# Two-layer encoder with differential attention, Fourier mixing and gated feed-forward

A Trainium2 kernel in Tile, and a series of changes to it. Each change is traced through the code, then its result is given.

The kernel normalises eight 128-row tiles of a 1024 by 1024 input and keeps their transpose on chip as a high and a low float32r part, `hTh` and `hTl`, so that `mm3` forms a precise product from three matmuls. Each of two layers projects queries, keys, values and a Fourier branch, and runs 64 attention blocks in a software pipeline whose steps also advance generators for the remaining projections, the Fourier branch and the output projection. The feed-forward part then builds most of its products from seven block products and closes with a layer norm. Tiles come from tagged pools with a fixed number of slots, and the recorded accesses of each tile order the engines and DMAs. `tc.issue_after` adds ordering edges on the tensor engine so that background work does not run ahead of the attention blocks.

## The inputs

The reference program's inputs, by name, type and shape:

~~~text
x: float32 [1, 1024, 1024]
ln_in_g: float32 [1024]
ln_in_b: float32 [1024]
w_in: float32 [2, 1024, 2048]
lam_params: float32 [2, 4, 32]
subln_g: float32 [2, 64]
w_f: float32 [2, 4, 128, 128]
b_f: float32 [2, 512]
w_o: float32 [2, 1024, 1024]
ln1_g: float32 [2, 1024]
ln1_b: float32 [2, 1024]
w_gu: float32 [2, 1024, 5632]
w_down: float32 [2, 2816, 1024]
ln2_g: float32 [2, 1024]
ln2_b: float32 [2, 1024]
~~~

## The kernel

This version passes the check below. Parts that the changes do not touch are left out, as marked.

~~~python
import itertools
import math
from contextlib import ExitStack, nullcontext
import numpy as np
import concourse.bass as bass
import concourse.tile as tile
from concourse import mybir
from concourse.masks import make_identity
from concourse._compat import with_exitstack
F32 = mybir.dt.float32
F16 = mybir.dt.float16
F32R = mybir.dt.float32r
AF = mybir.ActivationFunctionType
ALU = mybir.AluOpType
AX = mybir.AxisListType
P = 128
S = 1024
D = 1024
DEPTH = 2
NT = S // P
ND = D // P
ATT = 512
NH = 8
HD = 32
VD = 64
NG = 4
DFF = 2816
NF = DFF // P
QW = 2
TILES = [4, 5, 6, 7, 0, 1, 2, 3]
HOLD = 5
PRE = 4, 3
OFF = [(5, 4), (5, 4), (5, 4), (4, 3)]
GROUPS = [1] + [2] * 9 + [3]
FIRST, LAST = GROUPS[0], NF - GROUPS[-1]
UNITS1 = [0, 0, 1, 2, 1, 2, 2, 0, 2, 2, 2, 2, 0, 0]
UNITS = [2] * 14
LAG = 3
LASTU = [2] * 14 + [0] * 7
EA, EB = False, True
PLAN = {("3", 0): ["L2"], ("3", 1): ["R2"],
# ... lines 42 to 47 left out
AHEAD = {("3", i) for i in range(4)}
LOOK = 4
ALPHA = (2.0 * DEPTH) ** 0.25
EPS = 1e-5
LAM_INIT = [0.8 - 0.6 * math.exp(-0.3 * l) for l in range(DEPTH)]
BIG = 3.0e38
def f32(t):
    return t.bitcast(F32)
@with_exitstack
def encoder(ctx: ExitStack, tc: tile.TileContext, x, ln_in_g, ln_in_b, w_in, lam_params, subln_g,
            w_f, b_f, w_o, ln1_g, ln1_b, w_gu, w_down, ln2_g, ln2_b, dist_c, dft_c, grp_c, qsc_c, out):
    nc = tc.nc
    sb = ctx.enter_context(tc.tile_pool(name="sb", bufs=1))
    ps = ctx.enter_context(tc.tile_pool(name="ps", bufs=1, space=bass.MemoryType.PSUM))
    dr = ctx.enter_context(tc.tile_pool(name="dr", bufs=1, space=bass.MemoryType.DRAM))
    BUFS = {"v": 8, "stk": 4, "stq": 4, "aT": 6, "E": 6, "raw": 4, "w": 2, "st": 2, "su": 2, "on": 3, "dist": 1, "ot": 1}
    cnt = [0]
    def nm(s):
        cnt[0] += 1
        return f"{s}_{cnt[0]}"
    swap = [0]
    def blk(tag, shape=(P, 1024), dt=F32):
        if tag == "s":
            swap[0] ^= 1
            tag = ("su", "st")[swap[0]]
        return sb.tile(list(shape), dt, tag=tag, name=nm(tag), bufs=BUFS[tag])
    def small(shape, tag, bufs, dt=F32):
        return sb.tile(list(shape), dt, tag=tag, name=nm(tag), bufs=bufs)
    alt = [0]
    def bank(tag=None):
        if tag is None:
            alt[0] ^= 1
            tag = ("mm", "tr")[alt[0]]
        return ps.tile([P, 512], F32, tag=tag, name=nm(tag), bufs=2)
    def dbank():
        return ps.tile([P, 1024], F32, tag="S", name=nm("S"), bufs=2)
    def load(o, i):
        nc.sync.dma_start(out=o, in_=i)
    ident = sb.tile([P, P], F32, tag="ident", name="ident")
    make_identity(nc, ident)
    zero = sb.tile([P, 2], F32, tag="zero", name="zero")
    nc.gpsimd.memset(zero, 0.0)
    for shape, tag in (([P, 2, 6], "bst"), ([P, 4], "bmv")):
        nc.gpsimd.memset(small(shape, tag, 4), 0.0)
    mhalf = sb.tile([P, 1], F32, tag="mhalf", name="mhalf")
    nc.gpsimd.memset(mhalf, -0.5)
    qsc = sb.tile([P, NH // 2], F32, tag="qsc", name="qsc")
    load(qsc, qsc_c)
    bfT = sb.tile([P, DEPTH, NG], F32, tag="bfT", name="bfT")
    subg = sb.tile([P, DEPTH], F32, tag="subg", name="subg")
    nlam = sb.tile([P, DEPTH], F32, tag="nlam", name="nlam")
    lams = sb.tile([P, DEPTH, 2], F32, tag="lams", name="lams")
    hTh = sb.tile([P, ND, S], F32R, tag="hTh", name="hTh")
    hTl = sb.tile([P, ND, S], F32R, tag="hTl", name="hTl")
    h_dram = dr.tile([NT, P, D], F32, tag="h_dram", name="h_dram")
    u_dram = dr.tile([NG, P, S], F32, tag="u_dram", name="u_dram")
    a_dram = dr.tile([NH, P, ATT], F32, tag="a_dram", name="a_dram")
    def split(hi, lo, src, hi_eng, lo_eng):
        if hi_eng is nc.scalar:
            nc.scalar.copy(hi, src)
        else:
            hi_eng.tensor_copy(out=hi, in_=src)
        lo_eng.tensor_tensor(out=lo, in0=src, in1=f32(hi), op=ALU.subtract)
    def mm3(o, ah, al, bh, bl, start, stop, more=False):
        nc.tensor.matmul(o, ah, bh, start=start, stop=False, skip_group_check=more)
        nc.tensor.matmul(o, ah, bl, start=False, stop=False, skip_group_check=more)
        return nc.tensor.matmul(o, al, bh, start=False, stop=stop, skip_group_check=more)
    def load_params():
        lamp = blk("raw", (P, DEPTH, 4 * HD))
        lamm = blk("raw", (P, DEPTH, 2, HD))
        for l in range(DEPTH):
            load(bfT[:, l, :], b_f[l].rearrange("(g p) -> p g", p=P))
            for half in range(2):
                load(subg[half * VD:(half + 1) * VD, l:l + 1], subln_g[l].rearrange("(d o) -> d o", o=1))
            load(lamp[:, l, :], lam_params[l].rearrange("a d -> (a d)").partition_broadcast(P))
        lv = lamp.rearrange("p l (a b d) -> p l a b d", a=2, b=2)
        for l in range(DEPTH):
            nc.vector.tensor_tensor(out=lamm[:, l], in0=lv[:, l, :, 0, :], in1=lv[:, l, :, 1, :], op=ALU.mult)
            nc.vector.tensor_reduce(out=lams[:, l, :], in_=lamm[:, l], op=ALU.add, axis=AX.X)
            nc.scalar.activation(lams[:, l, :], lams[:, l, :], AF.Exp)
            nc.vector.tensor_tensor(out=nlam[:, l:l + 1], in0=lams[:, l, 1:2], in1=lams[:, l, 0:1], op=ALU.subtract)
            nc.vector.tensor_scalar_add(nlam[:, l:l + 1], nlam[:, l:l + 1], -LAM_INIT[l])
            nc.vector.tensor_scalar_mul(subg[:, l:l + 1], subg[:, l:l + 1], math.sqrt(VD) * (1.0 - LAM_INIT[l]))
    def load_dist(act=False):
        dist = blk("dist", (P, 2048), F16)
        for c in range(4):
            t = blk("raw", (P, 480))
            load(t, dist_c[:, c * 480:(c + 1) * 480])
            if act:
                nc.scalar.copy(dist[:, c * 480:(c + 1) * 480], t)
            else:
                nc.vector.tensor_copy(out=dist[:, c * 480:(c + 1) * 480], in_=t)
        return dist
    def load_ln(g, b):
        t = [blk("E"), blk("E")]
        load(t[0], g.partition_broadcast(P))
        load(t[1], b.partition_broadcast(P))
        return t
    def layer_norm(r, gb, eng=None, store=None):
        st = small([P, 2, 6], "bst", 4)
        for k in range(2):
            nc.vector.bn_stats(out=st[:, k, :], in_=r[:, k * 512:(k + 1) * 512])
        mv = small([P, 4], "bmv", 4)
        nc.vector.bn_aggr(out=mv[:, 0:2], in_=st)
        rs, nmr = mv[:, 2:3], mv[:, 3:4]
        nc.vector.tensor_scalar_add(rs, mv[:, 1:2], EPS)
        nc.gpsimd.tensor_tensor(out=rs, in0=rs, in1=mhalf, op=ALU.pow)
        nc.vector.tensor_scalar(out=nmr, in0=mv[:, 0:1], scalar1=rs, scalar2=-1.0, op0=ALU.mult, op1=ALU.mult)
        for c in [slice(0, D)] if store is None else [slice(0, D // 2), slice(D // 2, D)]:
            nc.scalar.activation(r[:, c], r[:, c], AF.Identity, bias=nmr, scale=rs)
            nc.vector.tensor_tensor(out=r[:, c], in0=r[:, c], in1=gb[0][:, c], op=ALU.mult)
            (eng or nc.gpsimd).tensor_tensor(out=r[:, c], in0=r[:, c], in1=gb[1][:, c], op=ALU.add)
            if store is not None:
                load(store[:, c], r[:, c])
    def transpose_in(r, i):
        for half in range(2):
            pt = bank("tr").rearrange("p (a b) -> p a b", a=4)
            for j in range(4):
                c = (half * 4 + j) * P
                nc.tensor.transpose(pt[:, j, :], r[:, c:c + P], ident)
            hi = hTh[:, half * 4:half * 4 + 4, i * P:(i + 1) * P]
            lo = hTl[:, half * 4:half * 4 + 4, i * P:(i + 1) * P]
            split(hi, lo, pt, nc.scalar, nc.vector)
    VH = 256
    def load_v(l):
        ts = []
        for k in range(4):
            t = blk("E", (P, 2, 2, VH), F32R)
            raw = blk("raw", (P, 2, VH))
            load(raw, w_in[l, k * 256:(k + 1) * 256, 2 * ATT:2 * ATT + VH].rearrange("(a p) c -> p a c", p=P))
            split(t[:, 0], t[:, 1], raw, nc.scalar, nc.vector if k % 2 and l == 0 else nc.gpsimd)
            ts.append(t)
        return ts
    def proj_v(i, ws):
        o = bank('mm')[:, 0:VH]
        sl = slice(i * P, (i + 1) * P)
        for dt in range(ND):
            w = ws[dt // 2]
            mm3(o, hTh[:, dt, sl], hTl[:, dt, sl], w[:, 0, dt % 2, :], w[:, 1, dt % 2, :], dt == 0, dt == ND - 1)
        t = blk("v", (P, 4, 4, VD), F32R)
        src = o.rearrange("p (a b d) -> p a b d", a=2, b=2)
        split(t[:, 0:2, 0::3, :], t[:, 0:2, 1:3, :], src, nc.scalar, nc.vector)
        return t
    def load_w128(l, c0, tag="w"):
        wh = blk(tag, (P, ND, P), F32R)
        wl = blk(tag, (P, ND, P), F32R)
        for part in range(2):
            raw = blk("raw", (P, 4, P))
            load(raw, w_in[l, part * 512:part * 512 + 512, c0:c0 + P].rearrange("(a p) c -> p a c", p=P))
            split(wh[:, part * 4:part * 4 + 4, :], wl[:, part * 4:part * 4 + 4, :], raw, nc.scalar, nc.gpsimd)
        return wh, wl
    def proj_t(wh, wl, half, o):
        sl = slice(half * 512, half * 512 + 512)
        for dt in range(ND):
            anchor[1] = mm3(o, wh[:, dt, :], wl[:, dt, :], hTh[:, dt, sl], hTl[:, dt, sl], dt == 0, dt == ND - 1)
            if dt < ND - 1:
                yield
    def proj_qk(l, pair, stacks):
        srcs = []
        parts = [(qk, half) for qk in range(2) for half in range(2)]
        if pair == 0:
            parts = [(qk, half) for half in ((1, 0) if l else (0, 1)) for qk in range(2)]
        ready = {}
        for n, (qk, half) in enumerate(parts):
            if qk not in ready:
                wh, wl = load_w128(l, qk * ATT + pair * P, "aT" if pair == 0 and qk else "w")
                ready[qk] = wh, wl, blk("s", (P, S), F32R), blk("s", (P, S), F32R)
            wh, wl, hi, lo = ready[qk]
            o = bank("mm")
            sl = slice(half * 512, half * 512 + 512)
            yield from proj_t(wh, wl, half, o)
            if qk == 0:
                sc = qsc[:, pair:pair + 1]
                nc.scalar.activation(hi[:, sl], o, AF.Copy, scale=sc)
                nc.vector.scalar_tensor_tensor(out=lo[:, sl], in0=o, scalar=sc, in1=f32(hi[:, sl]),
                                               op0=ALU.mult, op1=ALU.subtract)
            else:
                split(hi[:, sl], lo[:, sl], o, nc.scalar, nc.vector)
            if n < 3:
                yield "part"
        for qk in range(2):
            wh, wl, hi, lo = ready[qk]
            srcs.append((hi, hi, lo, lo) if qk == 0 else (hi, lo, hi, lo))
        for c in range(4):
            for qk in range(2):
                t = blk(("stk", "stq")[qk], (P, S), F32R)
                for j in range(4):
                    load(f32(t[j * HD:(j + 1) * HD, :]), f32(srcs[qk][j][c * HD:(c + 1) * HD, :]))
                stacks[qk].append(t)
        yield
    def proj_vt(l, pair, vs):
        wh, wl = load_w128(l, 2 * ATT + pair * P)
        for half in range(2):
            o = bank("mm")
            yield from proj_t(wh, wl, half, o)
            t = blk("raw", (P, 512))
            nc.scalar.copy(t, o)
            yield
            pt = bank("mm").rearrange("p (a b d) -> p a b d", a=4, b=2)
            for j in range(4):
                nc.tensor.transpose(pt[:, j], t[:, j * P:(j + 1) * P], ident)
            for j in range(4):
                v = vs[half * 4 + j]
                split(v[:, pair, 0::3, :], v[:, pair, 1:3, :], pt[:, j], nc.scalar, nc.vector)
    def proj_u(l, g):
        wh, wl = load_w128(l, 3 * ATT + g * P)
        o = bank("mm")
        yield from proj_t(wh, wl, 0, o)
        um = blk("raw", (P, 512))
        nc.scalar.copy(um, o)
        yield
        o = bank("mm")
        yield from proj_t(wh, wl, 1, o)
        up = blk("on", (P, 512))
        nc.vector.tensor_tensor(out=up, in0=o, in1=um, op=ALU.add)
        nc.vector.scalar_tensor_tensor(out=um, in0=o, scalar=-1.0, in1=um, op0=ALU.mult, op1=ALU.add)
        yield
        def tt(o, a, b, op):
            nc.gpsimd.tensor_tensor(out=o, in0=a, in1=b, op=op)
        def one(o, a):
            nc.gpsimd.tensor_copy(out=o, in_=a)
        add, sub = ALU.add, ALU.subtract
        f = blk("raw", (P, 512))
        tt(f[:, 1:256], um[:, 1:256], um[:, 257:512][:, ::-1], sub)
        one(f[:, 0:1], um[:, 0:1])
        tt(f[:, 256:511], um[:, 1:256], um[:, 257:512][:, ::-1], add)
        one(f[:, 511:512], um[:, 256:257])
        load(u_dram[g][:, 0:512], f)
        f = um
        tt(f[:, 256:512], up[:, 0:256], up[:, 256:512], add)
        v = up[:, 0:256]
        tt(v, v, up[:, 256:512], sub)
        tt(f[:, 1:128], v[:, 1:128], v[:, 129:256][:, ::-1], sub)
        one(f[:, 0:1], v[:, 0:1])
        tt(f[:, 128:255], v[:, 1:128], v[:, 129:256][:, ::-1], add)
        one(f[:, 255:256], v[:, 128:129])
        load(u_dram[g][:, 512:1024], f)
        yield
    anchor = [None, None]
    def step(gen):
        with tc.issue_after(anchor[0].ins):
            next(gen, None)
    def scores(blk_, c):
        h, qt, stacks = blk_["h"], blk_["qt"], blk_["stacks"]
        qs, ks = stacks[0][(h % 2) * 2 + c], stacks[1][(h % 2) * 2 + c]
        s = dbank()
        for half in range(2):
            anchor[0] = nc.tensor.matmul(s[:, half * 512:half * 512 + 512], qs[:, qt * P:qt * P + P],
                                         ks[:, half * 512:half * 512 + 512], start=True, stop=True)
        blk_["s"].append(s)
    def bias_min(blk_, c):
        h, qt, s = blk_["h"], blk_["qt"], blk_["s"][c]
        mn = small([P, 1], "mn", 8)
        e = blk("E")
        nc.vector.tensor_tensor_reduce(
            out=e, in0=s, in1=blk_["dist"][:, 896 - P * qt:896 - P * qt + S], op0=ALU.add, op1=ALU.min,
            scale=2.0 ** -(h + 1), scalar=BIG, accum_out=mn)
        blk_["mn"].append(mn)
        blk_["e"].append(e)
    def expo(blk_, c):
        if c == 0:
            blk_["z"] = small([P, 2], "z", 8)
        e = blk_["e"][c]
        nc.scalar.activation(e, e, AF.Exp, bias=blk_["mn"][c], scale=-1.0, accum_out=blk_["z"][:, c:c + 1])
    def combine(blk_):
        z, es, n = blk_["z"], blk_["e"], blk_["n"]
        rho = small([P, 1], "rho", 6)
        nc.vector.reciprocal(rho, z[:, 1:2])
        nc.vector.tensor_scalar(out=rho, in0=rho, scalar1=z[:, 0:1], scalar2=nlam[:, blk_["l"]:blk_["l"] + 1],
                                op0=ALU.mult, op1=ALU.mult)
        z2 = blk_["head"]["z2"][:, blk_["qt"]:blk_["qt"] + 1]
        nc.gpsimd.tensor_tensor(out=z2, in0=z[:, 0:1], in1=z[:, 0:1], op=ALU.mult)
# ... lines 320 to 324 left out
    def transpose_a(blk_, kh):
        pt = bank("tr").rearrange("p (a b) -> p a b", a=4)
        for j in range(4):
            c0 = (kh * 4 + j) * P
            anchor[0] = nc.tensor.transpose(pt[:, j, :], blk_["e"][0][:, c0:c0 + P], ident)
        blk_["pt"].append(pt)
    def evac_hi(blk_, kh):
        grp, qq = blk_["grp"], blk_["n"] % QW
        if qq == 0:
            grp["aT"].append([blk("aT", (P, 4, QW * P), F32R) for _ in range(2)])
        nc.scalar.copy(grp["aT"][kh][0][:, :, qq * P:qq * P + P], blk_["pt"][kh])
    def evac_lo(blk_, kh):
        qs = slice((blk_["n"] % QW) * P, (blk_["n"] % QW) * P + P)
        hi, lo = blk_["grp"]["aT"][kh]
        nc.vector.tensor_tensor(out=lo[:, :, qs], in0=blk_["pt"][kh], in1=f32(hi[:, :, qs]), op=ALU.subtract)
    def attn_v(blk_, kh):
        grp, h = blk_["grp"], blk_["h"]
        if kh == 0:
            grp["o"] = bank("mm")
        o = grp["o"][:, :QW * P]
        for kt in range(kh * 4, kh * 4 + 4):
            vt = blk_["vs"][kt].rearrange("p a b d -> p (a b d)")[:, h * P:(h + 1) * P]
            for part in range(2):
                nc.tensor.matmul(o, vt, grp["aT"][kh][part][:, kt % 4, :], start=(kt == 0 and part == 0),
                                 stop=(kt == NT - 1 and part == 1))
    def evac_o(blk_):
        grp = blk_["grp"]
        grp["ot"] = blk_["ot"][:, (blk_["n"] // QW) % 2, :]
        nc.scalar.copy(grp["ot"], grp["o"][:, :QW * P])
    def transpose_o(blk_):
        grp = blk_["grp"]
        grp["po"] = bank("mm").rearrange("p (a b) -> p a b", a=4)
        for qq in range(QW):
            nc.tensor.transpose(grp["po"][:, qq, :], grp["ot"][:, qq * P:qq * P + P], ident)
    def fold_o(blk_):
        pt, hd = blk_["grp"]["po"], blk_["head"]
        if "onat" not in hd:
            full = blk("on", (P, NT + 1, VD))
            hd["full"], hd["onat"] = full, full[:, 1:, :]
            if blk_["h"] == NH - 1:
                nc.gpsimd.memset(full[:, 0, :], 0.0)
        q0 = blk_["qt"] - (QW - 1)
        dst = hd["onat"][:, q0:q0 + QW, :]
        nc.scalar.copy(dst, pt[:, 0:QW, VD:2 * VD])
        nc.vector.tensor_tensor(out=dst, in0=pt[:, 0:QW, 0:VD], in1=dst, op=ALU.add)
    def norm_a(hd, q0, n):
        onat = hd["onat"][:, q0:q0 + n, :]
        sq = blk("on", (P, n, VD))
        nc.gpsimd.tensor_tensor(out=sq, in0=onat, in1=onat, op=ALU.mult)
        rs = small([P, n], "rs", 2)
        nc.vector.tensor_reduce(out=rs, in_=sq, op=ALU.add, axis=AX.X)
        nc.vector.scalar_tensor_tensor(out=rs, in0=hd["z2"][:, q0:q0 + n], scalar=EPS * VD, in1=rs, op0=ALU.mult,
                                       op1=ALU.add)
        nc.gpsimd.tensor_tensor(out=rs, in0=rs, in1=mhalf.broadcast_to([P, n]), op=ALU.pow)
        nc.gpsimd.tensor_tensor(out=onat, in0=onat, in1=rs.unsqueeze(2).broadcast_to([P, n, VD]), op=ALU.mult)
    def emit_half(l, h, hd, half):
# ... lines 381 to 389 left out
        g = subg[rows, l:l + 1]
        sl = slice(half * 512, half * 512 + 512)
        nc.scalar.activation(hTh[rows, h // 2, sl], pt[rows, :], AF.Copy, scale=g)
        nc.vector.scalar_tensor_tensor(out=hTl[rows, h // 2, sl], in0=pt[rows, :], scalar=g,
                                       in1=f32(hTh[rows, h // 2, sl]), op0=ALU.mult, op1=ALU.subtract)
    def reload(l, pair):
        g = subg[:, l:l + 1]
        for half in range(2):
            t = blk("raw", (P, 4, P))
            for b in range(2):
                src = a_dram[2 * pair + b].rearrange("p (q d) -> p q d", q=NT)
                load(t[:, :, b * VD:b * VD + VD], src[:, half * 4:half * 4 + 4, :])
            pt = bank("tr")
            for j in range(4):
                nc.tensor.transpose(pt[:, j * P:(j + 1) * P], t[:, j, :], ident)
            sl = slice(half * 512, half * 512 + 512)
            nc.scalar.activation(hTh[:, pair, sl], pt, AF.Copy, scale=g)
            nc.vector.scalar_tensor_tensor(out=hTl[:, pair, sl], in0=pt, scalar=g, in1=f32(hTh[:, pair, sl]),
                                           op0=ALU.mult, op1=ALU.subtract)
    def attention(l, vs, dist, first):
        stacks = [first] + [[[], []] for _ in range(3)]
        heads = [{} for _ in range(NH)]
        blocks = []
        ot = blk("ot", (P, 2, QW * P))
        n = 0
        for h in range(NH):
            for qt in range(NT):
                if qt % QW == 0:
                    grp = {"aT": []}
                blocks.append({"l": l, "h": h, "qt": qt, "n": n, "grp": grp, "vs": vs, "stacks": stacks[h // 2],
                               "head": heads[h], "dist": dist, "ot": ot, "s": [], "mn": [], "e": [], "pt": []})
                n += 1
        plan = [[proj_qk(l, 1, stacks[1]), proj_vt(l, 2, vs), proj_u(l, 0)],
                [proj_qk(l, 2, stacks[2]), proj_vt(l, 3, vs), proj_u(l, 1)],
                [proj_qk(l, 3, stacks[3]), proj_u(l, 2), proj_u(l, 3)],
                [fourier(l)]]
        hs = []
        up = Up(l, hs)
        wo = out_proj(l, hs, up)
        late = []
        gen = iter(())
        NB = len(blocks)
        def at(k, odd=False):
            return [blocks[k]] if 0 <= k < NB and (not odd or k % QW == QW - 1) else []
        for t in range(NB + 8):
            if t % 16 == 0:
# ... lines 436 to 439 left out
                if t // 16 == 3:
                    gen = itertools.chain(gen, itertools.takewhile(lambda x: x != "loads", wo))
                if t // 16 == 4:
                    gen = itertools.takewhile(lambda x: x != "late", wo)
            if t < NB and t % NT == 0:
                heads[t // NT]["z2"] = small([P, NT], "z2", 3)
            for b in at(t):
                scores(b, 0)
# ... lines 448 to 451 left out
            for b in at(t):
                bias_min(b, 0)
            for b in at(t - 4, True):
                attn_v(b, 0)
            step(gen)
# ... lines 457 to 496 left out
    def fourier(l):
# ... lines 498 to 505 left out
        load(gt, grp_c.rearrange("p (a c) -> p a c", a=3))
        wf = blk("raw", (P, NG, P))
        load(wf, w_f[l].rearrange("g k d -> k g d"))
        def matrices():
            for j in range(3):
                o = bank("mm")
                nc.tensor.matmul(o, gt[:, j, :], wf.rearrange("p g d -> p (g d)"), start=True, stop=True)
                cs = slice((j % 2) * 512, (j % 2) * 512 + 512)
                split(hTh[:, 2 + j // 2, cs], hTl[:, 2 + j // 2, cs], o, nc.scalar, nc.vector)
                yield
        fold, spec, mids = {}, {}, {}
        def rows(g):
            lh, ll = [blk("s" if g % 2 else "w", (P, 8, P), F32R) for _ in range(2)]
            for half in range(2):
                f = blk("raw", (P, 512))
                load(f, u_dram[g][:, half * 512:half * 512 + 512])
                pt = bank("mm").rearrange("p (a b) -> p a b", a=4)
                for j in range(4):
                    nc.tensor.transpose(pt[:, j, :], f[:, j * P:(j + 1) * P], ident)
                hs_ = slice(half * 4, half * 4 + 4)
                split(lh[:, hs_, :], ll[:, hs_, :], pt, nc.scalar, nc.vector)
                yield
            fold[g] = lh, ll
        def columns(g):
            lh, ll = fold.pop(g)
            def dft(o, terms):
                for n, (k, c0, w) in enumerate(terms):
                    mm3(o, lh[:, k, :], ll[:, k, :], tab[0][:, c0:c0 + w], tab[1][:, c0:c0 + w], n == 0,
                        n == len(terms) - 1)
            fh, fl = blk("s", (P, 2, 512), F32R), blk("s", (P, 2, 512), F32R)
            o = bank("mm")
            dft(o[:, 0:256], [(0, 0, 256), (1, 256, 256)])
            yield
            dft(o[:, 256:512], [(2, 512, 256), (3, 768, 256)])
            split(fh[:, :, 1::2], fl[:, :, 1::2], o.rearrange("p (a b) -> p a b", a=2), nc.scalar, nc.vector)
            yield
            o = bank("mm").rearrange("p (a b c) -> p a b c", a=2, b=2)
            dft(o[:, 0, 0, :], [(4, 1024, 128)])
            dft(o[:, 1, 0, :], [(5, 1152, 128)])
            yield
            dft(o[:, :, 1, :], [(6, 1280, 256), (7, 1536, 256)])
            even = [t.rearrange("p a (c r) -> p a r c", r=4)[:, :, 0::2][:, :, ::-1] for t in (fh, fl)]
            split(even[0], even[1], o, nc.scalar, nc.vector)
            mid = small([P, 2, 2], "mid", 4, F32R)
            for part, t in enumerate((fh, fl)):
                nc.gpsimd.tensor_copy(out=mid[:, part, :], in_=f32(t[:, 1, 0:1]).broadcast_to([P, 2]))
                nc.gpsimd.tensor_copy(out=t[:, 1, 0:1], in_=zero[:, 0:1])
            mids[g] = mid
            spec[g] = fh, fl
            yield
        def mat(g, a, c0):
            return [t[:, a, c0 + g * P:c0 + (g + 1) * P] for t in (hTh, hTl)]
        def evac(g, view, src):
            dh, dl, bias = view(hTh[:, 4 + g, :]), view(hTl[:, 4 + g, :]), bfT[:, l, g:g + 1]
            nc.scalar.activation(dh, src, AF.Identity, bias=bias)
            nc.vector.scalar_tensor_tensor(out=dl, in0=src, scalar=bias, in1=f32(dh), op0=ALU.add, op1=ALU.subtract)
        def channels(g):
            fh, fl = spec.pop(g)
            A = mat(g, 2, 0)
            for rev in range(2):
                B = mat(g, 3, 0) if rev else mat(g, 2, 512)
                ob = bank("mm")
                mm3(ob, A[0], A[1], fh[:, 0, :], fl[:, 0, :], True, False)
                yield
                mm3(ob, B[0], B[1], fh[:, 1, :], fl[:, 1, :], False, True)
                if rev:
                    evac(g, lambda t: t[:, 513:1024][:, ::-1], ob[:, 1:512])
                else:
                    evac(g, lambda t: t[:, 0:512], ob)
                yield
        order = [rows(0), matrices(), columns(0)]
        for g in range(1, NG):
            order += [rows(g), channels(g - 1), columns(g)]
        for part in order + [channels(NG - 1)]:
            yield from part
        o = bank("mm")
        for g in range(NG):
            A = mat(g, 2, 0)
            mm3(o[:, 2 * g:2 * g + 2], A[0], A[1], mids[g][:, 0, :], mids[g][:, 1, :], True, True)
        for g in range(NG):
            evac(g, lambda t: t[:, 512:513], o[:, 2 * g:2 * g + 1])
        yield
    def reloads(l):
        for pair in range(3):
            reload(l, pair)
            yield
    def out_proj(l, hs, up):
        ws = []
        order = [4, 5, 6, 7, 0, 1, 2, 3]
        gb = None
        for n, e in enumerate(order):
            if n == 5:
                yield "loads"
                gb = load_ln(ln1_g[l], ln1_b[l])
            tag = ("stk", "stk", "w", "s", "s", "stq", "stq", "aT")[n]
            wh, wl = blk(tag, (P, 1024), F32R), blk(tag, (P, 1024), F32R)
            for part in range(2):
                raw = blk("raw", (P, 512))
                cs = slice(part * 512, part * 512 + 512)
                load(raw, w_o[l, e * P:(e + 1) * P, cs])
                split(wh[:, cs], wl[:, cs], raw, nc.scalar, nc.gpsimd)
            ws.append((wh, wl))
        def part(i, o, ns):
            sl = slice(i * P, (i + 1) * P)
            for n in ns:
                e = order[n]
                for half in range(2):
                    cs = slice(half * 512, half * 512 + 512)
                    mm3(o[:, cs], hTh[:, e, sl], hTl[:, e, sl], ws[n][0][:, cs], ws[n][1][:, cs], n == 0, n == ND - 1)
                yield
        def close(i, o):
            r = blk("v")
            load(r, h_dram[i])
            nc.vector.scalar_tensor_tensor(out=r, in0=r, scalar=ALPHA, in1=o, op0=ALU.mult, op1=ALU.add)
            layer_norm(r, gb, nc.vector if i >= NT - 2 else None)
            hs.append(r)
            if i == 3:
                up.prepare()
            if i >= 2:
                up.operands(i - 2)
        os = [dbank(), dbank()]
        for i in range(2):
            yield from part(i, os[i], range(NG))
        yield from reloads(l)
        for i in range(2):
            yield from part(i, os[i], range(NG, ND - 1))
        yield "late"
        for i in range(2):
            for _ in part(i, os[i], [ND - 1]):
                pass
            close(i, os[i])
        for i in range(2, NT):
            o = dbank()
            for _ in part(i, o, range(ND)):
                pass
            close(i, o)
        up.operands(NT - 2)
        up.begin()
        for m in ORDER[:2]:
            up.product(0, m, None)
        for i in range(4, NT):
            if i == NT - 1:
                up.operands(i)
            up.sums(i, ((7, T1, T1),))
    H = 512
    T0, T1 = slice(0, H), slice(H, 2 * H)
    K0, K1 = slice(0, 4), slice(4, 8)
    ORDER = [2, 4, 5, 3, 6, 1, 7]
    LEFT = {1: ("00", "11", ALU.add), 2: ("01", "11", ALU.add), 3: ("00", None, None), 4: ("11", None, None),
            5: ("00", "10", ALU.add), 6: ("01", "00", ALU.subtract), 7: ("10", "11", ALU.subtract)}
    SUMS = {1: [("g0", 1), ("u1", 1)], 2: [("u0", 1), ("u1", -1)], 3: [("g1", 1), ("u1", 1)],
            4: [("g0", 1), ("u0", 1)], 5: [("g0", -1), ("g1", 1)], 6: [("u1", 1)], 7: [("g0", 1)]}
    class Up:
        def __init__(self, l, hs):
            self.l, self.hs = l, hs
            self.raw, self.left, self.open = {}, {}, set()
        def operand(self, src, hi, lo):
            pt = bank().rearrange("p (a b) -> p a b", a=4)
            for j in range(4):
                nc.tensor.transpose(pt[:, j, :], src[:, j * P:(j + 1) * P], ident)
            split(hi, lo, pt, nc.scalar, nc.vector)
        def prepare(self):
            t = blk("dist", (P, 2, H))
            self.temp, self.wraw = t[:, 0].rearrange("p (a b) -> p a b", a=4), [t[:, 1], blk("ot", (P, H))]
            self.load(0)
            for m in ORDER[:2]:
                self.produce(0, m, "aT")
            names = [(6, "E"), (6, "E"), (1, "aT"), (1, "aT"), (7, "E"), (7, "aT")]
            self.cross = {1: [], 6: [], 7: []}
            for m, tag in names:
                self.cross[m].append([blk(tag, (P, 2, H), F32R) for _ in range(2)])
        def begin(self):
            t = blk("su"), blk("su")
            self.sum = {"g0": t[0][:, T0], "u0": t[0][:, T1], "g1": t[1][:, T0], "u1": t[1][:, T1]}
        def right(self, m, kt):
            if m in self.cross:
                t = self.cross[m][kt // 2]
                return t[0][:, kt % 2, :], t[1][:, kt % 2, :]
            k, c = {2: (kt, T0), 4: (4 + kt, T0), 5: (4 + kt, T1), 3: (kt, T1)}[m]
            return hTh[:, k, c], hTl[:, k, c]
        def operands(self, i):
            r, sl = self.hs[i], slice(i * P, (i + 1) * P)
            first, second = (T0, T1) if i < 4 else (T1, T0)
            kf, ks = (K0, K1) if i < 4 else (K1, K0)
            self.operand(r[:, first], hTh[:, kf, sl], hTl[:, kf, sl])
            t = blk("raw", (P, H))
            nc.gpsimd.tensor_tensor(out=t, in0=r[:, second], in1=r[:, first], op=ALU.subtract)
            self.operand(t, hTh[:, ks, sl], hTl[:, ks, sl])
            if i < 4:
                return
            self.sums(i, ((6, T0, T0), (1, T0, T1)))
# ... lines 697 to 707 left out
        def load(self, j):
            for name, tag in (("01", "on"), ("11", "raw"), ("00", "raw"), ("10", "on")):
                k, c = int(name[0]), int(name[1])
                t = blk(tag, (P, 4, P))
                c0 = c * DFF + j * P
                load(t, w_gu[self.l, k * H:k * H + H, c0:c0 + P].rearrange("(a p) c -> p a c", p=P))
                self.raw[j, name] = t
        def produce(self, j, m, tag="stk"):
            a, b, op = LEFT[m]
            t = blk(tag, (P, 2, 4, P), F32R)
            src = self.raw[j, a]
            if b is not None:
                if m in (2, 5):
                    src = self.temp
                nc.gpsimd.tensor_tensor(out=src, in0=self.raw[j, a], in1=self.raw[j, b], op=op)
            split(t[:, 0], t[:, 1], src, nc.scalar, nc.gpsimd)
            self.left[j, m] = t
# ... lines 725 to 754 left out
        def raws(self):
            q = [blk("stq") for _ in range(4)]
            self.A = [q[0][:, T0], q[1][:, T0], q[2][:, T0], q[3][:, T0], q[3][:, T1]]
            self.B = {"12": q[0][:, T1], "T": q[1][:, T1], "11": q[2][:, T1], "21": self.wraw[0], "22": self.wraw[1]}
        def slot(self, n, name):
            return self.A[(["11", "22", "21", "12", "S"].index(name) - n) % 5]
        def place(self, j, x):
            n, c = (j - FIRST) // 2, (j - FIRST) % 2
            return self.slot(n, str(int(x) + 1) + str(2 - c))
    CHAIN = [("2", "11"), ("1", "11"), ("6", "12"), ("7", "22"), ("4", "21"), ("5", "22"), ("3", "12")]
    def down7(l, hs, up, pairs):
        B = up.B
        def fetch(n, name):
            if n < len(pairs):
                j, c = pairs[n] + 2 - int(name[0]), int(name[1]) - 1
                load(B[name], w_down[l, j * P:(j + 1) * P, c * H:c * H + H])
        def comb(o, a, b, op, eng=None):
            (eng or nc.gpsimd).tensor_tensor(out=o, in0=a, in1=b, op=op)
        add, sub = ALU.add, ALU.subtract
# ... lines 774 to 777 left out
        def left(n, p):
            t = blk("st", (P, 2, H), F32R)
            split(t[:, 0], t[:, 1], up.slot(n, LEFT7[p]), nc.scalar, nc.vector if EA else nc.gpsimd)
            operands[n, p, 0] = t
        def right(n, p):
            t = blk("w", (P, 2, H), F32R)
            split(t[:, 0], t[:, 1], B[RIGHT7[p]], nc.scalar, nc.vector if EB else nc.gpsimd)
            operands[n, p, 1] = t
            if p in DONE7:
                fetch(n + 1, DONE7[p])
        def sums(n, what):
            A = {k: up.slot(n, k) for k in ("11", "12", "21", "22", "S")}
# ... lines 790 to 808 left out
        NEXT = {a[0]: b[0] for a, b in zip(CHAIN, CHAIN[1:] + CHAIN[:1])}
# ... lines 810 to 836 left out
    def ffn(l, hs, up, finish, ahead):
        def load_down(group):
            wd = {}
            for half in range(2):
                for j in group:
                    t = blk("stk" if len(group) == 3 and (half or j == group[2]) else "w", (P, 2, H), F32R)
                    raw = up.wraw[len(wd) % 2]
                    load(raw, w_down[l, j * P:(j + 1) * P, half * H:half * H + H])
                    split(t[:, 0], t[:, 1], raw, nc.scalar, nc.vector if half == 0 else nc.gpsimd)
                    wd[j, half] = t
            return wd
        def down(group, wd, first, order):
            last = None
            for u, (i, half) in enumerate(order):
# ... lines 851 to 872 left out
        for n, size in enumerate(GROUPS):
# ... lines 874 to 877 left out
            for k in range(size * len(ORDER)):
                jj, m = seq[(j * len(ORDER)) + k]
                pos = j * len(ORDER) + k
                if m == ORDER[2] and jj + 1 < NF:
                    up.load(jj + 1)
                while made < len(seq) and made < pos + LOOK:
                    up.produce(*seq[made])
                    made += 1
                if pos > 1:
                    prev = lagged[-LAG] if len(lagged) >= LAG else None
                    with tc.issue_after(prev.ins) if prev else nullcontext():
                        up.product(jj, m, acts)
                for _ in range(0 if n == 0 else UNITS1[k] if n == 1 else (UNITS if size == 2 else LASTU)[k]):
                    step(units)
                lagged.append(up.unit)
                if size == 3 and k == 14:
                    acts[LAST] = blk("st", (P, S), F32R), blk("st", (P, S), F32R)
                    for x, c in (("1", T1), ("0", T0)):
                        split(acts[LAST][0][:, c], acts[LAST][1][:, c], up.place(LAST, x), nc.scalar, nc.vector)
            if n == 0:
                wd = load_down([0])
                for name in ("11", "12", "21", "22"):
                    r0, c0 = (FIRST + 2 - int(name[0])) * P, (int(name[1]) - 1) * H
                    load(up.B[name], w_down[l, r0:r0 + P, c0:c0 + H])
            j += size
        done = list(range(LAST, NF))
        wd = load_down(done)
        gb, extra = ahead()
        for i, half in down(done, wd, False, [(i, half) for i in TILES for half in range(2)]):
            if half:
                finish(i, hs[i], gb)
        return extra
    def enter(i, r):
        load(h_dram[i], r)
        transpose_in(r, i)
    rs = [blk("v") for _ in range(NT)]
    for i in range(NT):
        load(rs[i], x[i * P:(i + 1) * P, :])
        if i == 0:
            gb = load_ln(ln_in_g, ln_in_b)
        if i == 2:
            wv = load_v(0)
    for i in range(NT):
        layer_norm(rs[i], gb)
        enter(i, rs[i])
    load_params()
    dist = load_dist()
    for l in range(DEPTH):
        order = TILES if l else list(range(NT))
        vs = {i: proj_v(i, wv) for i in order[:PRE[l]]}
        stacks = [[], []]
        gen = proj_qk(l, 0, stacks)
        for _ in range(2):
            for x_ in gen:
                if x_ == "part":
                    break
        vs.update({i: proj_v(i, wv) for i in order[PRE[l]:HOLD]})
        for _ in gen:
            pass
        with tc.issue_after(anchor[1].ins):
            vs.update({i: proj_v(i, wv) for i in order[HOLD:]})
        hs, up = attention(l, vs, dist, stacks)
        def finish(i, r, gb, l=l, hs=hs):
            dst = out[i * P:(i + 1) * P, :] if l == DEPTH - 1 else h_dram[i]
            layer_norm(r, gb, nc.vector if i in ((2, 3) if l < DEPTH - 1 else (1, 2, 3)) else None, dst if i == TILES[-1] else None)
            if i != TILES[-1]:
                load(dst, r)
            if l == DEPTH - 1:
                return
            n = TILES.index(i)
            for k in TILES[n - 2:n - 1] if n < NT - 1 else TILES[n - 2:]:
                transpose_in(hs[k], k)
        def ahead(l=l):
            gb = load_ln(ln2_g[l], ln2_b[l])
            return gb, (load_v(l + 1), load_dist(True)) if l + 1 < DEPTH else (None, None)
        wv, dist = ffn(l, hs, up, finish, ahead)
def _tables():
    p = np.arange(P)[:, None]
    xx = np.arange(1920)[None, :]
    dist = np.abs(p - (xx - 896)).astype(np.float32)
    def cs(fn, ns, ss):
        a = (np.asarray(ns, np.int64)[:, None] * np.asarray(ss, np.int64)[None, :]) % S
        return fn(2.0 * np.pi * a / S)
    def tiles(t):
        return [t[i:i + P] for i in range(0, len(t), P)]
    r2, r4 = np.arange(256), np.arange(P)
    ee = np.concatenate([cs(np.cos, r2, 4 * r4), cs(np.sin, r2, 4 * r4)], axis=1)
# ... lines 965 to 975 left out
_INS = ["x", "ln_in_g", "ln_in_b", "w_in", "lam_params", "subln_g", "w_f", "b_f", "w_o", "ln1_g", "ln1_b",
        "w_gu", "w_down", "ln2_g", "ln2_b"]
def kernel(**inputs):
# ... lines 979 to 982 left out
    for name in _INS:
# ... lines 984 to 987 left out
        args.append(nc.dram_tensor(f"in_{name}", a.shape, mybir.dt.from_np(a.dtype), kind="ExternalInput").ap())
    for name, a in _tables().items():
        arrays[f"in_{name}"] = a
        args.append(nc.dram_tensor(f"in_{name}", a.shape, mybir.dt.from_np(a.dtype), kind="ExternalInput").ap())
    args.append(nc.dram_tensor("out_0", (S, D), F32, kind="ExternalOutput").ap())
# ... lines 993 to 997 left out
~~~

## The check

Each version is built for the chip and then run in the instruction-level simulator with its race detector on. The run must end, and the outputs must be finite and agree with the reference within bounds. A version can fail by a data race (a PSUM bank conflict among them), a semaphore race, a deadlock, NaN or inf, wrong values, a read of memory that it has not written, or a refusal by the build. The simulator fills memory that was never written with NaN and refuses most reads of bytes that still belong to an earlier tile. Tile gives a tile its slot at its first write; tiles of one tag take their slots in the order in which the code first writes them, while other ready work may be reordered; a deadlock over slots is found when the kernel is built.

## Change 1, to the kernel above

This one passes the check and is taken as given; some later changes start from it.

~~~diff
--- before.py
+++ after.py
@@ -421,8 +421,8 @@
                 n += 1
         plan = [[proj_qk(l, 1, stacks[1]), proj_vt(l, 2, vs), proj_u(l, 0)],
                 [proj_qk(l, 2, stacks[2]), proj_vt(l, 3, vs), proj_u(l, 1)],
-                [proj_qk(l, 3, stacks[3]), proj_u(l, 2), proj_u(l, 3)],
-                [fourier(l)]]
+                [proj_qk(l, 3, stacks[3]), proj_u(l, 2)],
+                [proj_u(l, 3), fourier(l)]]
         hs = []
         up = Up(l, hs)
         wo = out_proj(l, hs, up)
~~~

## Change 2, on top of change 1

~~~diff
--- before.py
+++ after.py
@@ -92,7 +92,6 @@
     mhalf = sb.tile([P, 1], F32, tag="mhalf", name="mhalf")
     nc.gpsimd.memset(mhalf, -0.5)
     qsc = sb.tile([P, NH // 2], F32, tag="qsc", name="qsc")
-    load(qsc, qsc_c)
     bfT = sb.tile([P, DEPTH, NG], F32, tag="bfT", name="bfT")
     subg = sb.tile([P, DEPTH], F32, tag="subg", name="subg")
     nlam = sb.tile([P, DEPTH], F32, tag="nlam", name="nlam")
@@ -116,9 +115,6 @@
         lamp = blk("raw", (P, DEPTH, 4 * HD))
         lamm = blk("raw", (P, DEPTH, 2, HD))
         for l in range(DEPTH):
-            load(bfT[:, l, :], b_f[l].rearrange("(g p) -> p g", p=P))
-            for half in range(2):
-                load(subg[half * VD:(half + 1) * VD, l:l + 1], subln_g[l].rearrange("(d o) -> d o", o=1))
             load(lamp[:, l, :], lam_params[l].rearrange("a d -> (a d)").partition_broadcast(P))
         lv = lamp.rearrange("p l (a b d) -> p l a b d", a=2, b=2)
         for l in range(DEPTH):
@@ -159,6 +155,57 @@
             (eng or nc.gpsimd).tensor_tensor(out=r[:, c], in0=r[:, c], in1=gb[1][:, c], op=ALU.add)
             if store is not None:
                 load(store[:, c], r[:, c])
+    NR = 3 * ND + DEPTH
+    def load_rows():
+        t = blk("on", (P, P))
+        for j, v in enumerate((ln_in_g, ln_in_b)):
+            load(t[j * ND:j * ND + ND, :], v.rearrange("(j p) -> j p", p=P))
+        load(t[2 * ND:3 * ND, :], b_f.rearrange("l (g p) -> (l g) p", p=P))
+        for half in range(2):
+            load(t[3 * ND:NR, half * VD:(half + 1) * VD], subln_g)
+        return t
+    def spread_ln(t):
+        pt = bank("tr")
+        nc.tensor.transpose(pt[:, 0:NR], t[0:NR, :], ident[0:NR, 0:NR])
+        cols = blk("on", (P, NR))
+        nc.scalar.copy(cols, pt[:, 0:NR])
+        ob, og = dbank(), dbank()
+        for k, o in ((0, og), (1, ob)):
+            w = blk("stq", (P, ND, P))
+            col = cols[:, k * ND:k * ND + ND].unsqueeze(2).broadcast_to([P, ND, P])
+            if k:
+                nc.gpsimd.tensor_copy(out=w, in_=col)
+            else:
+                nc.scalar.copy(w, col)
+            for j in range(ND):
+                nc.tensor.transpose(o[:, j * P:(j + 1) * P], w[:, j, :], ident)
+        b = blk("E")
+        nc.scalar.copy(b, ob)
+        nc.gpsimd.tensor_copy(out=bfT.rearrange("p l g -> p (l g)"), in_=cols[:, 2 * ND:3 * ND])
+        for l in range(DEPTH):
+            nc.gpsimd.tensor_scalar(out=subg[:, l:l + 1], in0=cols[:, 3 * ND + l:3 * ND + l + 1],
+                                    scalar1=math.sqrt(VD) * (1.0 - LAM_INIT[l]), scalar2=1.0, op0=ALU.mult,
+                                    op1=ALU.mult)
+        return og, b, ob
+    turn = [None]
+    def enter_norm(r, gb, i):
+        st = small([P, 2, 6], "bst", 4)
+        with tc.issue_after(turn[0].ins) if turn[0] else nullcontext():
+            for k in range(2):
+                nc.vector.bn_stats(out=st[:, k, :], in_=r[:, k * 512:(k + 1) * 512])
+        mv = small([P, 4], "bmv", 4)
+        nc.vector.bn_aggr(out=mv[:, 0:2], in_=st)
+        rs = mv[:, 2:3]
+        nc.vector.tensor_scalar_add(rs, mv[:, 1:2], EPS)
+        nc.gpsimd.tensor_tensor(out=rs, in0=rs, in1=mhalf, op=ALU.pow)
+        for k, c in enumerate([slice(0, D // 2), slice(D // 2, D)] if i < 2 else [slice(0, D)]):
+            turn[0] = nc.vector.scalar_tensor_tensor(out=r[:, c], in0=r[:, c], scalar=mv[:, 0:1], in1=gb[0][:, c],
+                                                     op0=ALU.subtract, op1=ALU.mult)
+            nc.scalar.activation(r[:, c], r[:, c], AF.Copy, scale=rs)
+            if i == 0 or i == 1 and k:
+                turn[0] = nc.vector.tensor_tensor(out=r[:, c], in0=r[:, c], in1=gb[2][:, c], op=ALU.add)
+            else:
+                nc.gpsimd.tensor_tensor(out=r[:, c], in0=r[:, c], in1=gb[1][:, c], op=ALU.add)
     def transpose_in(r, i):
         for half in range(2):
             pt = bank("tr").rearrange("p (a b) -> p a b", a=4)
@@ -912,16 +959,18 @@
         transpose_in(r, i)
     rs = [blk("v") for _ in range(NT)]
     for i in range(NT):
-        load(rs[i], x[i * P:(i + 1) * P, :])
         if i == 0:
-            gb = load_ln(ln_in_g, ln_in_b)
-        if i == 2:
+            rows_ = load_rows()
+            for c in (slice(0, D // 2), slice(D // 2, D)):
+                load(rs[i][:, c], x[i * P:(i + 1) * P, c])
+            gb = spread_ln(rows_)
             wv = load_v(0)
+        else:
+            load(rs[i], x[i * P:(i + 1) * P, :])
+    load(qsc, qsc_c)
     for i in range(NT):
-        layer_norm(rs[i], gb)
+        enter_norm(rs[i], gb, i)
         enter(i, rs[i])
-    load_params()
-    dist = load_dist()
     for l in range(DEPTH):
         order = TILES if l else list(range(NT))
         vs = {i: proj_v(i, wv) for i in order[:PRE[l]]}
@@ -932,6 +981,9 @@
                 if x_ == "part":
                     break
         vs.update({i: proj_v(i, wv) for i in order[PRE[l]:HOLD]})
+        if l == 0:
+            load_params()
+            dist = load_dist(True)
         for _ in gen:
             pass
         with tc.issue_after(anchor[1].ins):
~~~

The change loads the input norm's parameters, `bfT` and `subg` as rows, spreads them by transposes in `spread_ln`, adds `enter_norm`, and calls `load_params` and `load_dist` later. Two things are to be checked: whether `og` and `ob` keep their "S" slots until the last read in `enter_norm`, and whether `subg` carries its constant factor exactly once after `spread_ln` and `load_params`.

`ob, og = dbank(), dbank()` makes two tiles of tag "S", and `bufs=2` gives each its own slot. `og` is read as `gb[0]` in all eight `enter_norm` calls. `ob` is read by `nc.scalar.copy(b, ob)` and as `gb[2]` in three adds: two halves of tile 0 and one of tile 1. The next `dbank` calls are made during `attention`, in `scores` and `out_proj`, and the code reaches them after those eight calls. A slot passes on only when its recorded readers are done, so both tiles last.

`spread_ln` writes each column of `subg` with `scalar1=math.sqrt(VD) * (1.0 - LAM_INIT[l])`, which is 6.4 for layer 0 and about 5.16 for layer 1. `load_params`, called later, no longer loads `subg`, yet it still runs `nc.vector.tensor_scalar_mul(subg[:, l:l + 1], ...)` with the same factor. That instruction reads the scaled column and writes it back, so the factors become 40.96 and about 26.6.

`reload` scales attention output by this `g`. `close` adds its projection to `ALPHA` times the residual, so the norm cannot cancel the excess, and the outputs are wrong.

Verdict: it gives wrong values.

Result: the version gave wrong values.

~~~text
output 0 (1, 1024, 1024): relative error 1.294e+00 (under 2e-2 is asked for); farthest at (0, 241, 984): 9.720257759094238 for -13.58676815032959
~~~

## Change 3, on top of change 1

~~~diff
--- before.py
+++ after.py
@@ -92,7 +92,6 @@
     mhalf = sb.tile([P, 1], F32, tag="mhalf", name="mhalf")
     nc.gpsimd.memset(mhalf, -0.5)
     qsc = sb.tile([P, NH // 2], F32, tag="qsc", name="qsc")
-    load(qsc, qsc_c)
     bfT = sb.tile([P, DEPTH, NG], F32, tag="bfT", name="bfT")
     subg = sb.tile([P, DEPTH], F32, tag="subg", name="subg")
     nlam = sb.tile([P, DEPTH], F32, tag="nlam", name="nlam")
@@ -116,9 +115,6 @@
         lamp = blk("raw", (P, DEPTH, 4 * HD))
         lamm = blk("raw", (P, DEPTH, 2, HD))
         for l in range(DEPTH):
-            load(bfT[:, l, :], b_f[l].rearrange("(g p) -> p g", p=P))
-            for half in range(2):
-                load(subg[half * VD:(half + 1) * VD, l:l + 1], subln_g[l].rearrange("(d o) -> d o", o=1))
             load(lamp[:, l, :], lam_params[l].rearrange("a d -> (a d)").partition_broadcast(P))
         lv = lamp.rearrange("p l (a b d) -> p l a b d", a=2, b=2)
         for l in range(DEPTH):
@@ -127,7 +123,6 @@
             nc.scalar.activation(lams[:, l, :], lams[:, l, :], AF.Exp)
             nc.vector.tensor_tensor(out=nlam[:, l:l + 1], in0=lams[:, l, 1:2], in1=lams[:, l, 0:1], op=ALU.subtract)
             nc.vector.tensor_scalar_add(nlam[:, l:l + 1], nlam[:, l:l + 1], -LAM_INIT[l])
-            nc.vector.tensor_scalar_mul(subg[:, l:l + 1], subg[:, l:l + 1], math.sqrt(VD) * (1.0 - LAM_INIT[l]))
     def load_dist(act=False):
         dist = blk("dist", (P, 2048), F16)
         for c in range(4):
@@ -159,6 +154,57 @@
             (eng or nc.gpsimd).tensor_tensor(out=r[:, c], in0=r[:, c], in1=gb[1][:, c], op=ALU.add)
             if store is not None:
                 load(store[:, c], r[:, c])
+    NR = 3 * ND + DEPTH
+    def load_rows():
+        t = blk("on", (P, P))
+        for j, v in enumerate((ln_in_g, ln_in_b)):
+            load(t[j * ND:j * ND + ND, :], v.rearrange("(j p) -> j p", p=P))
+        load(t[2 * ND:3 * ND, :], b_f.rearrange("l (g p) -> (l g) p", p=P))
+        for half in range(2):
+            load(t[3 * ND:NR, half * VD:(half + 1) * VD], subln_g)
+        return t
+    def spread_ln(t):
+        pt = bank("tr")
+        nc.tensor.transpose(pt[:, 0:NR], t[0:NR, :], ident[0:NR, 0:NR])
+        cols = blk("on", (P, NR))
+        nc.scalar.copy(cols, pt[:, 0:NR])
+        ob, og = dbank(), dbank()
+        for k, o in ((0, og), (1, ob)):
+            w = blk("stq", (P, ND, P))
+            col = cols[:, k * ND:k * ND + ND].unsqueeze(2).broadcast_to([P, ND, P])
+            if k:
+                nc.gpsimd.tensor_copy(out=w, in_=col)
+            else:
+                nc.scalar.copy(w, col)
+            for j in range(ND):
+                nc.tensor.transpose(o[:, j * P:(j + 1) * P], w[:, j, :], ident)
+        b = blk("E")
+        nc.scalar.copy(b, ob)
+        nc.gpsimd.tensor_copy(out=bfT.rearrange("p l g -> p (l g)"), in_=cols[:, 2 * ND:3 * ND])
+        for l in range(DEPTH):
+            nc.gpsimd.tensor_scalar(out=subg[:, l:l + 1], in0=cols[:, 3 * ND + l:3 * ND + l + 1],
+                                    scalar1=math.sqrt(VD) * (1.0 - LAM_INIT[l]), scalar2=1.0, op0=ALU.mult,
+                                    op1=ALU.mult)
+        return og, b, ob
+    turn = [None]
+    def enter_norm(r, gb, i):
+        st = small([P, 2, 6], "bst", 4)
+        with tc.issue_after(turn[0].ins) if turn[0] else nullcontext():
+            for k in range(2):
+                nc.vector.bn_stats(out=st[:, k, :], in_=r[:, k * 512:(k + 1) * 512])
+        mv = small([P, 4], "bmv", 4)
+        nc.vector.bn_aggr(out=mv[:, 0:2], in_=st)
+        rs = mv[:, 2:3]
+        nc.vector.tensor_scalar_add(rs, mv[:, 1:2], EPS)
+        nc.gpsimd.tensor_tensor(out=rs, in0=rs, in1=mhalf, op=ALU.pow)
+        for k, c in enumerate([slice(0, D // 2), slice(D // 2, D)] if i < 2 else [slice(0, D)]):
+            turn[0] = nc.vector.scalar_tensor_tensor(out=r[:, c], in0=r[:, c], scalar=mv[:, 0:1], in1=gb[0][:, c],
+                                                     op0=ALU.subtract, op1=ALU.mult)
+            nc.scalar.activation(r[:, c], r[:, c], AF.Copy, scale=rs)
+            if i == 0 or i == 1 and k:
+                turn[0] = nc.vector.tensor_tensor(out=r[:, c], in0=r[:, c], in1=gb[2][:, c], op=ALU.add)
+            else:
+                nc.gpsimd.tensor_tensor(out=r[:, c], in0=r[:, c], in1=gb[1][:, c], op=ALU.add)
     def transpose_in(r, i):
         for half in range(2):
             pt = bank("tr").rearrange("p (a b) -> p a b", a=4)
@@ -912,16 +958,18 @@
         transpose_in(r, i)
     rs = [blk("v") for _ in range(NT)]
     for i in range(NT):
-        load(rs[i], x[i * P:(i + 1) * P, :])
         if i == 0:
-            gb = load_ln(ln_in_g, ln_in_b)
-        if i == 2:
+            rows_ = load_rows()
+            for c in (slice(0, D // 2), slice(D // 2, D)):
+                load(rs[i][:, c], x[i * P:(i + 1) * P, c])
+            gb = spread_ln(rows_)
             wv = load_v(0)
+        else:
+            load(rs[i], x[i * P:(i + 1) * P, :])
+    load(qsc, qsc_c)
     for i in range(NT):
-        layer_norm(rs[i], gb)
+        enter_norm(rs[i], gb, i)
         enter(i, rs[i])
-    load_params()
-    dist = load_dist()
     for l in range(DEPTH):
         order = TILES if l else list(range(NT))
         vs = {i: proj_v(i, wv) for i in order[:PRE[l]]}
@@ -932,6 +980,9 @@
                 if x_ == "part":
                     break
         vs.update({i: proj_v(i, wv) for i in order[PRE[l]:HOLD]})
+        if l == 0:
+            load_params()
+            dist = load_dist(True)
         for _ in gen:
             pass
         with tc.issue_after(anchor[1].ins):
~~~

The change builds the input norm's parameters, `bfT` and the scaled `subg` in `spread_ln`, normalises with `enter_norm`, and reduces `load_params` to the lambda terms, called later with `load_dist`. Two things are to be checked: whether `subg` carries its constant factor exactly once when it is read, and whether `og` and `ob` hold their "S" slots until the last read in `enter_norm`.

`load_rows` puts `subln_g` in rows 24 and 25 of `t`, once in each 64-column half, and the transpose turns them into columns 24 and 25 of `cols`. `nc.gpsimd.tensor_scalar` multiplies column `3 * ND + l` by `math.sqrt(VD) * (1.0 - LAM_INIT[l])` and by 1.0, and writes `subg[:, l:l + 1]`. `load_params` now loads `lamp` and computes `lamm`, `lams` and `nlam`, so its later call leaves `subg` as `spread_ln` made it. `reload` and `emit_half` therefore read a value with the factor applied once.

Tag "S" has two slots, one for `og` and one for `ob`. `og` is read in all eight `enter_norm` calls, `ob` by the copy into `b` and by three vector adds. The next `dbank` calls are inside `attention`, after those reads in the code, and a slot waits for its recorded readers. The operands are legal too: the Trainium skill's page "PSUM — Partial Sum Buffer" bars GpSimd from PSUM and allows VectorE one PSUM tensor input. GpSimd adds from `b`, and each vector instruction takes just `og` or `ob` there.

Verdict: it passes the check.

Result: the version passed the check.

## Change 4, on top of change 3

~~~diff
--- before.py
+++ after.py
@@ -115,6 +115,9 @@
         lamp = blk("raw", (P, DEPTH, 4 * HD))
         lamm = blk("raw", (P, DEPTH, 2, HD))
         for l in range(DEPTH):
+            load(bfT[:, l, :], b_f[l].rearrange("(g p) -> p g", p=P))
+            for half in range(2):
+                load(subg[half * VD:(half + 1) * VD, l:l + 1], subln_g[l].rearrange("(d o) -> d o", o=1))
             load(lamp[:, l, :], lam_params[l].rearrange("a d -> (a d)").partition_broadcast(P))
         lv = lamp.rearrange("p l (a b d) -> p l a b d", a=2, b=2)
         for l in range(DEPTH):
@@ -185,7 +188,7 @@
             nc.gpsimd.tensor_scalar(out=subg[:, l:l + 1], in0=cols[:, 3 * ND + l:3 * ND + l + 1],
                                     scalar1=math.sqrt(VD) * (1.0 - LAM_INIT[l]), scalar2=1.0, op0=ALU.mult,
                                     op1=ALU.mult)
-        return og, b, ob
+        return og, b
     turn = [None]
     def enter_norm(r, gb, i):
         st = small([P, 2, 6], "bst", 4)
@@ -202,7 +205,7 @@
                                                      op0=ALU.subtract, op1=ALU.mult)
             nc.scalar.activation(r[:, c], r[:, c], AF.Copy, scale=rs)
             if i == 0 or i == 1 and k:
-                turn[0] = nc.vector.tensor_tensor(out=r[:, c], in0=r[:, c], in1=gb[2][:, c], op=ALU.add)
+                turn[0] = nc.vector.tensor_tensor(out=r[:, c], in0=r[:, c], in1=gb[1][:, c], op=ALU.add)
             else:
                 nc.gpsimd.tensor_tensor(out=r[:, c], in0=r[:, c], in1=gb[1][:, c], op=ALU.add)
     def transpose_in(r, i):
~~~

The change puts the loads of `bfT` and `subg` back into `load_params` and lets `enter_norm` add the bias from `b` alone, dropping `ob` from the returned tuple. Two things are to be checked: whether `b` is complete and keeps its "E" slot through every add in `enter_norm`, and whether `subg` still holds the scaled values when `emit_half` and `reload` read it.

`nc.scalar.copy(b, ob)` moves all 1024 columns, after the eight transposes per tile have filled `ob`. `b` is one "E" tile and `load_v(0)` writes four more, five of the six slots. The next "E" tiles come from `bias_min` inside `attention`, after the eight `enter_norm` calls in the code. Every add reads `gb[1]`, and the slot is held until the last of them, so the bias is complete throughout.

`spread_ln` runs at `i == 0` of the input loop and writes `subg` with the factor, 6.4 for layer 0 and about 5.16 for layer 1. `load_params` runs later, inside the first layer. Its restored `load(subg[half * VD:(half + 1) * VD, l:l + 1], ...)` covers partitions 0 to 63 and 64 to 127 for both values of `l`. The two writes touch the same bytes, so they are ordered as the code gives them and the DMA is last.

After these loads `load_params` computes just the lambda terms, ending with the add on `nlam`. `subg` is left holding bare `subln_g`. `emit_half` and `reload` scale with it, so attention enters the residual sum 6.4 and 5.16 times too small. The reload of `bfT` writes equal values and is harmless.

Verdict: it gives wrong values.

Result: the version gave wrong values.

~~~text
output 0 (1, 1024, 1024): relative error 1.203e+00 (under 2e-2 is asked for); farthest at (0, 137, 665): 13.128785133361816 for -10.477927207946777
~~~

## Change 5, to the kernel above

~~~diff
--- before.py
+++ after.py
@@ -251,38 +251,13 @@
                 split(v[:, pair, 0::3, :], v[:, pair, 1:3, :], pt[:, j], nc.scalar, nc.vector)
     def proj_u(l, g):
         wh, wl = load_w128(l, 3 * ATT + g * P)
-        o = bank("mm")
-        yield from proj_t(wh, wl, 0, o)
-        um = blk("raw", (P, 512))
-        nc.scalar.copy(um, o)
-        yield
-        o = bank("mm")
-        yield from proj_t(wh, wl, 1, o)
-        up = blk("on", (P, 512))
-        nc.vector.tensor_tensor(out=up, in0=o, in1=um, op=ALU.add)
-        nc.vector.scalar_tensor_tensor(out=um, in0=o, scalar=-1.0, in1=um, op0=ALU.mult, op1=ALU.add)
-        yield
-        def tt(o, a, b, op):
-            nc.gpsimd.tensor_tensor(out=o, in0=a, in1=b, op=op)
-        def one(o, a):
-            nc.gpsimd.tensor_copy(out=o, in_=a)
-        add, sub = ALU.add, ALU.subtract
-        f = blk("raw", (P, 512))
-        tt(f[:, 1:256], um[:, 1:256], um[:, 257:512][:, ::-1], sub)
-        one(f[:, 0:1], um[:, 0:1])
-        tt(f[:, 256:511], um[:, 1:256], um[:, 257:512][:, ::-1], add)
-        one(f[:, 511:512], um[:, 256:257])
-        load(u_dram[g][:, 0:512], f)
-        f = um
-        tt(f[:, 256:512], up[:, 0:256], up[:, 256:512], add)
-        v = up[:, 0:256]
-        tt(v, v, up[:, 256:512], sub)
-        tt(f[:, 1:128], v[:, 1:128], v[:, 129:256][:, ::-1], sub)
-        one(f[:, 0:1], v[:, 0:1])
-        tt(f[:, 128:255], v[:, 1:128], v[:, 129:256][:, ::-1], add)
-        one(f[:, 255:256], v[:, 128:129])
-        load(u_dram[g][:, 512:1024], f)
-        yield
+        for half in range(2):
+            o = bank("mm")
+            yield from proj_t(wh, wl, half, o)
+            t = blk("raw", (P, 512))
+            nc.scalar.copy(t, o)
+            load(u_dram[g][:, half * 512:half * 512 + 512], t)
+            yield
     anchor = [None, None]
     def step(gen):
         with tc.issue_after(anchor[0].ins):
~~~

The change replaces the sum-and-difference stages of `proj_u` with a plain copy of each half of the projection to `u_dram[g]`. Two things are to be checked: whether the contents of `u_dram[g]` are what `rows` and the `dft` terms in `columns` expect, and whether each "raw" tile `t` keeps its slot until its store has read it.

`rows(g)` loads `u_dram[g]` in two halves and transposes it into eight chunks `lh[:, k, :]` of 128 entries. `columns` then uses chunks 0 and 1 for `o[:, 0:256]`, chunks 2 and 3 for `o[:, 256:512]`, chunks 4 and 5 alone for one quarter each, and chunks 6 and 7 for the last two. The removed lines prepared exactly this: `um` was the first half minus the second, and `f[:, 1:256]` held `um[n]` minus `um[512-n]`, so one stored entry combined four samples.

Now chunk `k` holds the plain samples 128`k` to 128`k`+127. The odd columns of `fh[:, 0]` are formed from chunks 0 and 1, that is from samples 0 to 255; the other 768 samples do not enter them. A transform over 1024 samples needs every sample in every frequency. `channels` carries these false spectra into `hTh[:, 4 + g, :]`, which `out_proj` multiplies by `w_o`, so the outputs are wrong.

Each `t` is a "raw" tile, written by `nc.scalar.copy(t, o)` and read by its store. The release of the slot depends on both accesses, so the stores read intact data.

Verdict: it gives wrong values.

Result: the version gave wrong values.

~~~text
output 0 (1, 1024, 1024): relative error 5.589e-01 (under 2e-2 is asked for); farthest at (0, 696, 467): -10.915271759033203 for 4.3758769035339355
~~~

## Change 6, on top of change 3

~~~diff
--- before.py
+++ after.py
@@ -185,7 +185,7 @@
             nc.gpsimd.tensor_scalar(out=subg[:, l:l + 1], in0=cols[:, 3 * ND + l:3 * ND + l + 1],
                                     scalar1=math.sqrt(VD) * (1.0 - LAM_INIT[l]), scalar2=1.0, op0=ALU.mult,
                                     op1=ALU.mult)
-        return og, b, ob
+        return og, b
     turn = [None]
     def enter_norm(r, gb, i):
         st = small([P, 2, 6], "bst", 4)
@@ -202,7 +202,7 @@
                                                      op0=ALU.subtract, op1=ALU.mult)
             nc.scalar.activation(r[:, c], r[:, c], AF.Copy, scale=rs)
             if i == 0 or i == 1 and k:
-                turn[0] = nc.vector.tensor_tensor(out=r[:, c], in0=r[:, c], in1=gb[2][:, c], op=ALU.add)
+                turn[0] = nc.vector.tensor_tensor(out=r[:, c], in0=r[:, c], in1=gb[1][:, c], op=ALU.add)
             else:
                 nc.gpsimd.tensor_tensor(out=r[:, c], in0=r[:, c], in1=gb[1][:, c], op=ALU.add)
     def transpose_in(r, i):
~~~

The change drops `ob` from what `spread_ln` returns and makes the vector-engine adds in `enter_norm` read the bias from `gb[1]`, the SBUF tile `b`. Two things are to be checked: whether `b` holds the whole of `ob` and keeps its "E" slot until the last add, and whether the "S" slot of `ob` passes to a later `dbank` only after the copy into `b`.

`nc.scalar.copy(b, ob)` reads the whole [P, 1024] tile after the eight transposes into `ob`, so `b` carries all 1024 bias values on every partition. `spread_ln` now returns `(og, b)`, and index 1 is `b` for the vector adds of tile 0 and the second half of tile 1 as well as for the GpSimd adds. Tag "E" has six slots: `b` takes one and `load_v(0)` four. The next "E" tiles are written by `bias_min` in `attention`, after all eight `enter_norm` calls in the code. The release of `b` depends on every recorded add, so it lasts to the last one.

Tag "S" has two slots, for `og` and `ob`. The reader of `ob` is the copy into `b`; the readers of `og` are the eight tiles' `scalar_tensor_tensor` instructions. `scores` in `attention` makes the next "S" tiles. One can take the slot of `ob` once the copy has finished, the other the slot of `og` after tile 7. These reads wait on nothing from `attention`, so no circle forms, and the adds see the same bias from SBUF.

Verdict: it passes the check.

Result: the version passed the check.

## Change 7, to the kernel above

~~~diff
--- before.py
+++ after.py
@@ -537,8 +537,8 @@
             dft(o[:, 0:256], [(0, 0, 256), (1, 256, 256)])
             yield
             dft(o[:, 256:512], [(2, 512, 256), (3, 768, 256)])
-            split(fh[:, :, 1::2], fl[:, :, 1::2], o.rearrange("p (a b) -> p a b", a=2), nc.scalar, nc.vector)
             yield
+            split(fh[:, :, 0:256], fl[:, :, 0:256], o.rearrange("p (a b) -> p a b", a=2), nc.scalar, nc.vector)
             o = bank("mm").rearrange("p (a b c) -> p a b c", a=2, b=2)
             dft(o[:, 0, 0, :], [(4, 1024, 128)])
             dft(o[:, 1, 0, :], [(5, 1152, 128)])
~~~

The change moves the first split in `columns` past a `yield` and points it at columns 0 to 255 of `fh` and `fl` instead of the odd columns. Two things are to be checked: whether the two splits together write each column of `fh` and `fl` once, in the order `channels` expects, and whether the first `o` keeps its "mm" slot until the moved split has read it.

`fh` and `fl` are new tiles of shape (P, 2, 512). The moved split writes columns 0 to 255 of both planes. The second split goes through `even`, which takes residues 0 and 2 of every four columns, so it writes all 256 even columns. Together they write the even columns below 256 twice and leave the 128 odd columns from 257 to 511 of each plane unwritten. Half of the first split's values are lost as well.

The first `o` is read by the moved split before the name is bound to the next `bank("mm")`. Its slot is released only after both instructions of that split, so crossing the `yield` does it no harm.

After `rows(1)`, `channels(0)` starts with `mm3(ob, A[0], A[1], fh[:, 0, :], fl[:, 0, :], True, False)`, which reads all 512 columns. `blk("s")` draws from "st" and "su", two reused slots each, which `proj_qk` filled earlier with `hi` and `lo`. The unwritten columns still belong to a slot's previous tile, so the read is refused there. On a chip it would take in stale numbers.

Verdict: it reads memory that it has not written, or goes out of bounds.

Result: the version read memory that it had not written, or went out of bounds.

~~~text
RuntimeError: Attempt to read data for sbuf tensor st_896_4171 (id: 611) accessed memory that's potentially conflicting with
  - st_670_3203 (line 73, id: 464)
~~~
